# Start-up hand-over of the weight-split counters between the Vector, Scalar and Pool engines

A Trainium2 kernel in raw Bass, reviewed for correctness before it was run.

## The reference

~~~python
import math
import jax, jax.numpy as jnp
from jax import lax
import numpy as np
D_MODEL = 2048
BATCH = 1
SEQ = 512
DEPTH = 1
CHUNK = 64
Q_BLOCK = 128
HEAD_DIM = 128
N_FOX_HEADS = 8
N_SB_HEADS = 8
D_FOX = N_FOX_HEADS * HEAD_DIM
D_SB = N_SB_HEADS * HEAD_DIM
D_MIX = D_FOX + D_SB
D_IN = 4 * D_FOX + 3 * D_SB + N_FOX_HEADS
N_KEYS = 128
N_EXPERTS = N_KEYS * N_KEYS
PEER_HEADS = 8
PEER_TOPK = 16
PEER_DKEY = 256
PEER_HALF = PEER_DKEY // 2
PEER_TOK_BLOCK = 128
EPS = 1e-6
kernel_name = "fox_stickbreak_peer_hybrid_block"
def rmsnorm(x, g):
    xf = x.astype(jnp.float32)
    r = lax.rsqrt(jnp.mean(xf * xf, axis=-1, keepdims=True) + EPS)
    return (xf * r).astype(x.dtype) * g
def fox_block(q_blk, k_ctx, v_ctx, c_q, c_k, t0):
    logits = jnp.einsum('bhqd,bhkd->bhqk', q_blk, k_ctx,
                        preferred_element_type=jnp.float32) * (HEAD_DIM ** -0.5)
    logits = logits + c_q[..., :, None] - c_k[..., None, :]
    tq = t0 + jnp.arange(q_blk.shape[2])
    tk = jnp.arange(k_ctx.shape[2])
    mask = tk[None, :] <= tq[:, None]
    logits = jnp.where(mask, logits, -jnp.inf)
    p = jax.nn.softmax(logits, axis=-1)
    return jnp.einsum('bhqk,bhkd->bhqd', p.astype(v_ctx.dtype), v_ctx)
def stick_breaking_block(q_blk, k_ctx, v_ctx, t0):
    z = jnp.einsum('bhqd,bhkd->bhqk', q_blk, k_ctx,
                   preferred_element_type=jnp.float32) * (HEAD_DIM ** -0.5)
    tq = t0 + jnp.arange(q_blk.shape[2])
    tk = jnp.arange(k_ctx.shape[2])
    mask = tk[None, :] < tq[:, None]
    log_beta = jax.nn.log_sigmoid(z)
    log_1mb = jnp.where(mask, jax.nn.log_sigmoid(-z), 0.0)
    suffix = lax.cumsum(log_1mb, axis=3, reverse=True) - log_1mb
    a = jnp.where(mask, jnp.exp(log_beta + suffix), 0.0)
    return jnp.einsum('bhqk,bhkd->bhqd', a.astype(v_ctx.dtype), v_ctx)
def hybrid_mixer(xn, w_in, b_forget, q_norm_g, k_norm_g, w_out):
    B, S, _ = xn.shape
    proj = xn @ w_in
    def heads(t, n_heads):
        return t.reshape(B, S, n_heads, HEAD_DIM).transpose(0, 2, 1, 3)
    o = 0
    q_f = rmsnorm(heads(proj[..., o:o + D_FOX], N_FOX_HEADS), q_norm_g); o += D_FOX
    k_f = rmsnorm(heads(proj[..., o:o + D_FOX], N_FOX_HEADS), k_norm_g); o += D_FOX
    v_f = heads(proj[..., o:o + D_FOX], N_FOX_HEADS); o += D_FOX
    gate_f = jax.nn.sigmoid(proj[..., o:o + D_FOX]); o += D_FOX
    q_s = heads(proj[..., o:o + D_SB], N_SB_HEADS); o += D_SB
    k_s = heads(proj[..., o:o + D_SB], N_SB_HEADS); o += D_SB
    v_s = heads(proj[..., o:o + D_SB], N_SB_HEADS); o += D_SB
    f_logit = proj[..., o:o + N_FOX_HEADS].astype(jnp.float32) + b_forget
    log_f = jax.nn.log_sigmoid(f_logit)
    c = jnp.cumsum(log_f, axis=1).transpose(0, 2, 1)
    fox_out, sb_out = [], []
    for i in range(S // Q_BLOCK):
        t0 = i * Q_BLOCK
        end = t0 + Q_BLOCK
        fox_out.append(fox_block(q_f[:, :, t0:end], k_f[:, :, :end], v_f[:, :, :end],
                                 c[:, :, t0:end], c[:, :, :end], t0))
        sb_out.append(stick_breaking_block(q_s[:, :, t0:end], k_s[:, :, :end],
                                           v_s[:, :, :end], t0))
    fox = jnp.concatenate(fox_out, axis=2).transpose(0, 2, 1, 3).reshape(B, S, D_FOX)
    sb = jnp.concatenate(sb_out, axis=2).transpose(0, 2, 1, 3).reshape(B, S, D_SB)
    mixed = jnp.concatenate([fox * gate_f, sb], axis=-1)
    return mixed @ w_out
def peer_ffn(xn, w_pq, sub_keys, u, v):
    B, S, D = xn.shape
    T = B * S
    xt = xn.reshape(T, D)
    q = (xt @ w_pq).reshape(T, PEER_HEADS, 2, PEER_HALF)
    s = jnp.einsum('thcd,hcnd->thcn', q, sub_keys,
                   preferred_element_type=jnp.float32)
    s1, i1 = lax.top_k(s[:, :, 0], PEER_TOPK)
    s2, i2 = lax.top_k(s[:, :, 1], PEER_TOPK)
    cand = (s1[..., :, None] + s2[..., None, :]).reshape(T, PEER_HEADS, PEER_TOPK * PEER_TOPK)
    cidx = (i1[..., :, None] * N_KEYS + i2[..., None, :]).reshape(T, PEER_HEADS, PEER_TOPK * PEER_TOPK)
    top_s, pos = lax.top_k(cand, PEER_TOPK)
    idx = jnp.take_along_axis(cidx, pos, axis=-1)
    g = jax.nn.softmax(top_s, axis=-1).astype(xn.dtype)
    n_blk = T // PEER_TOK_BLOCK
    E = PEER_HEADS * PEER_TOPK
    def block(args):
        xb, ib, gb = args
        ub = u[ib]
        h = jax.nn.gelu(jnp.einsum('ted,td->te', ub, xb), approximate=False)
        vb = v[ib]
        return jnp.einsum('te,ted->td', gb * h, vb)
    out = lax.map(block, (xt.reshape(n_blk, PEER_TOK_BLOCK, D),
                          idx.reshape(n_blk, PEER_TOK_BLOCK, E),
                          g.reshape(n_blk, PEER_TOK_BLOCK, E)))
    return out.reshape(B, S, D)
def setup_inputs(seed: int = 0) -> dict:
    key = jax.random.key(seed)
    ks = jax.random.split(key, 14)
    f32 = jnp.float32
    nrm = lambda k, shape, scale: jax.random.normal(k, shape, f32) * scale
    return {
        "x": jax.random.normal(ks[0], (BATCH, SEQ, D_MODEL), f32),
        "attn_norm_g": 1.0 + nrm(ks[1], (DEPTH, D_MODEL), 0.02),
        "w_in": nrm(ks[2], (DEPTH, D_MODEL, D_IN), D_MODEL ** -0.5),
        "b_forget": 3.0 + nrm(ks[3], (DEPTH, N_FOX_HEADS), 0.5),
        "q_norm_g": 1.0 + nrm(ks[4], (DEPTH, HEAD_DIM), 0.02),
        "k_norm_g": 1.0 + nrm(ks[5], (DEPTH, HEAD_DIM), 0.02),
        "w_out": nrm(ks[6], (DEPTH, D_MIX, D_MODEL), D_MIX ** -0.5),
        "ffn_norm_g": 1.0 + nrm(ks[7], (DEPTH, D_MODEL), 0.02),
        "w_peer_q": nrm(ks[8], (DEPTH, D_MODEL, PEER_HEADS * PEER_DKEY), D_MODEL ** -0.5),
        "peer_sub_keys": nrm(ks[9], (DEPTH, PEER_HEADS, 2, N_KEYS, PEER_HALF), PEER_HALF ** -0.5),
        "peer_u": nrm(ks[10], (DEPTH, N_EXPERTS, D_MODEL), D_MODEL ** -0.5),
        "peer_v": nrm(ks[11], (DEPTH, N_EXPERTS, D_MODEL), PEER_HEADS ** -0.5),
    }
def reference(x, attn_norm_g, w_in, b_forget, q_norm_g, k_norm_g, w_out,
              ffn_norm_g, w_peer_q, peer_sub_keys, peer_u, peer_v):
    h = x
    for l in range(DEPTH):
        xn = rmsnorm(h, attn_norm_g[l])
        h = h + hybrid_mixer(xn, w_in[l], b_forget[l], q_norm_g[l], k_norm_g[l], w_out[l])
        hn = rmsnorm(h, ffn_norm_g[l])
        h = h + peer_ffn(hn, w_peer_q[l], peer_sub_keys[l], peer_u[l], peer_v[l])
    return h
_drawn_inputs = setup_inputs
def setup_inputs(seed=0):
    import zlib
    import numpy as np
    out = dict(_drawn_inputs(seed))
    spreads = {}
    factors = {'q_norm_g': 7.606, 'k_norm_g': 6.608}
    for name, (base, spread) in spreads.items():
        noise = np.random.default_rng([zlib.crc32(name.encode()), seed]).standard_normal(out[name].shape)
        drawn = base * np.exp(spread * noise) if base else spread * noise
        out[name] = __import__('jax').numpy.asarray(drawn.astype(out[name].dtype))
    for name, factor in factors.items():
        out[name] = (out[name] * factor).astype(out[name].dtype)
    return out
~~~

## The kernel before

This version failed with a semaphore race:

~~~text
SemaphoreRace: Pool (I-943) increments semaphore 112:lo_done from 1 to 2 and is not ordered after SP (I-64)'s wait for it >= 1, which can be met by DVE (I-4599) (incremented it to 1) and also by this update: on hardware the wait may pass after either.
~~~

Parts that the change does not touch are left out, as marked.

~~~python
from contextlib import ExitStack
import concourse.bass as bass
from concourse import mybir
F32 = mybir.dt.float32
F32R = mybir.dt.float32r
BF16 = mybir.dt.bfloat16
U32 = mybir.dt.uint32
ALU = mybir.AluOpType
ACT = mybir.ActivationFunctionType
AX = mybir.AxisListType
P = 128
T = 512
D = 2048
TB = T // P
KC = D // P
HD = 128
NFOX = 8
NSB = 8
HEADS = NFOX + NSB
PH = 8
TOPK = 16
NKEYS = 128
GRP = 4
NGRP = NKEYS // GRP
CH = D // 512
LAG = 17
DB = TB - 1
TD = DB * P
PT = 32
PB = 16
UT = TD - PT - PB
FULL = UT // 32
PQ = P // PT
NMAIN = NGRP - LAG
GT = 32
NGC = TD // GT
GATE_FROM = 16
GATE_STEP = 2
GATE_UNITS = DB * 32 // GATE_STEP
GATE_PARTS = (2, 5)
LOOK_ORDER = (2, 0, 1, 3)
LOOK_AT = {1: GATE_FROM, 3: GATE_FROM + 38}
TURN_AT = (13, GATE_FROM + 12, GATE_FROM + 28)
PAIR_TURN = GATE_FROM + 40
GM = 6
SLOTS = PH * TOPK
PN = SLOTS // PQ
ACT_ROWS = [_b for _b in range(0, (TD - PT - PB) // 4, 2 * GATE_STEP)]
assert GATE_STEP == 2
QB = P // PB
NB = SLOTS // QB
DOT_UNITS = sorted([8, 9, 11, 12, 13, 14, 15] + list(range(20, 39)) + list(range(21, 38, 3)) +
# ... lines 53 to 55 left out
EPS = 1e-6
SQ_ACT = (0, 2, 3)
SCALE = float(HD) ** -0.5
LOWEST = -3.0e38
MASKED = -1.0e30
N_FOX = 1
N_SB = N_FOX + 4 * NFOX
N_OUT = N_SB + 3 * NSB
N_PQ = N_OUT + CH * (HEADS // 4)
N_PRO = N_PQ + 2 * PH
N_MAIN = N_PRO + GRP * LAG
N_TAIL = N_MAIN + 2 * GRP * NMAIN
N_END = N_TAIL + GRP * LAG
N_PROUNITS = GRP * LAG
LO_DVE = N_PRO + 4
assert N_PQ % 2 == 1 and (LO_DVE - N_PQ) % 2 == 0
assert GATE_STEP * GATE_UNITS == DB * 32 and GATE_FROM + GATE_UNITS < N_PROUNITS - 2
M_PQ = N_OUT
M_PRO = M_PQ + 2 * PH
M_MAIN = M_PRO + GRP * LAG
ROW_BUFS = 3
TURN_AHEAD = 3
FC = 40
TAIL_SETS = [(0,)] + [(_r, _r + 1) for _r in range(1, LAG, 2)]
SET_START = [sum(CH * len(_q) for _q in TAIL_SETS[:_n]) for _n in range(len(TAIL_SETS))]
TAIL_UNITS = [(_n, _c, _r) for _n, _q in enumerate(TAIL_SETS) for _c in range(CH) for _r in _q]
assert LAG % 2 == 1 and len(TAIL_UNITS) == GRP * LAG
SLOT_COUNTS = [GM - (_r % 5 == 4) for _r in range(NMAIN)]
# ... lines 84 to 86 left out
GROUP_SLOTS = []
# ... lines 88 to 91 left out
V_ORDER = [0, *range(LAG, NGRP), *range(1, LAG)]
def group_loads(r):
    return r + 1 + 1 + max(0, r - NMAIN)
FOX_OFF = [P * i * (i + 1) // 2 for i in range(TB + 1)]
COL_OFF = [0]
for _j in range(TB):
    COL_OFF.append(COL_OFF[-1] + P * (TB - _j))
TRI = FOX_OFF[TB]
SPLIT_COLS = TB - 1
SP_COLS = COL_OFF[SPLIT_COLS]
def build(nc, x, attn_g, w_f, w_in, b_forget, q_g, k_g, w_out, ffn_g, ffn_row, w_pq, sub_keys, u, v, u_rows,
          v_rows, out):
    ctx = ExitStack()
    with ctx:
        def sb(name, shape, dt=F32):
            return ctx.enter_context(nc.sbuf_tensor(name, shape, dt))
        def sem(name):
            return ctx.enter_context(nc.semaphore(name))
        gate_dram = nc.dram_tensor("gate_scratch", [NGRP, P, NGC, GRP * GT], F32, kind="Internal").ap()
        act_dram = nc.dram_tensor("act_scratch", [NKEYS, P, UT], F32, kind="Internal").ap()
        pair_dram = nc.dram_tensor("pair_scratch", [PB, D], F32, kind="Internal").ap()
        acc_dram = nc.dram_tensor("acc_scratch", [P, DB, D], F32, kind="Internal").ap()
# ... lines 114 to 202 left out
        psum = ctx.enter_context(nc.psum_tensor("bank", [P, 8 * 512], F32))
# ... lines 204 to 206 left out
        TURN_BANKS = [banks[b] for b in (6, 7, 0, 1, 2, 3)]
        CHUNK_BANKS = [[banks[6], banks[7], banks[4], banks[5]], banks[0:4]]
        GATE_BANKS = [banks[6], banks[7], banks[3], banks[1]]
        DENSE_BANKS = [banks[5:8], banks[0:3]]
# ... lines 211 to 223 left out
        hi_done = sem("hi_done")
        lo_done = sem("lo_done")
        unit_done = sem("unit_done")
        freed = [sem(f"gemm_freed{s}") for s in range(2)]
# ... lines 228 to 320 left out
        def load(sp, k, src, i=0, stride=0):
# ... lines 322 to 324 left out
            else:
                sp.wait_ge(lo_done, k - 1 + stride * i)
            sp.dma_start(raw[s][:], src).then_inc(raw_loaded[s], 16)
        def split_hi(act, k, i=0, stride=0):
# ... lines 329 to 332 left out
            nc.scalar.activation(wh[s][:], raw[s][:], ACT.Copy).then_inc(hi_done, 1)
        def split_lo(pool, k, i=0, stride=0):
            s = k % 2
            pool.wait_ge(hi_done, k + 1 + stride * i)
            nc.gpsimd.tensor_tensor(wl[s][:], raw[s][:], wh[s][:].bitcast(F32),
                                    ALU.subtract).then_inc(lo_done, 1)
        def gemm(pe, k, m, i=0, stride=0, mstride=0, width=T, between=None, pair=gemm_bank):
            s, b = k % 2, m % 2
            w_h = wh[s][:].rearrange("p (c e) -> p c e", e=P)
            w_l = wl[s][:].rearrange("p (c e) -> p c e", e=P)
            pe.wait_ge(lo_done, k + 1 + stride * i)
            if not (isinstance(i, int) and m + mstride * i < 2):
                pe.wait_ge(freed[b], m // 2 + (mstride // 2) * i)
# ... lines 346 to 355 left out
        def chunk_unit(pe, k, set_, first, final, a_hi, a_lo, prev, i=0, stride=0, each=False, by_block=False):
            s = k % 2
            w_h = wh[s][:].rearrange("p (e n) -> p e n", e=GRP)
            w_l = wl[s][:].rearrange("p (e n) -> p e n", e=GRP)
            pe.wait_ge(lo_done, k + 1 + stride * i)
            order = [(e, tb) for tb in range(len(set_)) for e in range(GRP)] if by_block else \
                [(e, tb) for e in range(GRP) for tb in range(len(set_))]
# ... lines 363 to 413 left out
        def norm_gemm(pe, k, m, z):
# ... lines 415 to 424 left out
            for c in range(TURN_AHEAD):
                turn_chunk(pe, z, c, range(DB, TB))
            pe.wait_ge(lo_done, k + 1)
            if m >= 2:
                pe.wait_ge(freed[b], m // 2)
# ... lines 430 to 450 left out
            return 2 * GROUP_SLOTS[r].start + second * len(GROUP_SLOTS[r]) + j
        def tail_weights(buf, r, j=None):
            q = (r + 1) // 2
            first = 8 * (q % 2) + 4 * (r - TAIL_SETS[q][0])
            if j is None:
                return buf[:, first:first + GRP, 0:TD].rearrange("p e (c t) -> p e c t", t=GT)
            return buf[:, first + j, 0:TD]
        def wait_from(eng, s, n):
            if not zero(n):
                eng.wait_ge(s, n)
        def evacuated(eng, m, i=0, ms=0):
            eng.wait_ge(freed[m % 2], m // 2 + 1 + (ms // 2) * i)
        def fox_at(buf, i):
            return buf[:, FOX_OFF[i]:FOX_OFF[i + 1]]
        def col_at(buf, j):
            return buf[:, COL_OFF[j]:COL_OFF[j + 1]]
        def mixed_at(h):
            if isinstance(h, int):
                return mixed[:, h * T:(h + 1) * T]
            return mixed[:, bass.ds(h * T, T)]
        @block.sync
        def _(sp):
            for tb in range(TB):
                sp.dma_start(acc[:, tb, :], x[tb * P:(tb + 1) * P, :]).then_inc(x_loaded[tb], 16)
            sp.dma_start(raw[0][:, 0:KC * PH], w_f).then_inc(raw_loaded[0], 16)
            sp.dma_start(gains[:, 0, :], attn_g).then_inc(const_loaded, 16)
            sp.dma_start(gains[:, 1, :], ffn_g).then_inc(const_loaded, 16)
            sp.dma_start(qk_gain[:, 0:1], q_g).then_inc(const_loaded, 16)
            sp.dma_start(qk_gain[:, 1:2], k_g).then_inc(const_loaded, 16)
            sp.dma_start(bf[:], b_forget).then_inc(const_loaded, 16)
            for n in (1, 2):
                load(sp, n, w_in[n - 1])
            with sp.Fori(0, (N_OUT - 3) // 2) as i:
                for k in (3, 4):
                    load(sp, k, w_in[i * 2 + k - 1], i, 2)
            load(sp, N_OUT, w_out[0])
            load(sp, N_OUT + 1, w_out[1])
            load(sp, N_OUT + 2, w_out[2])
            load(sp, N_OUT + 3, w_out[3])
            for tb in range(TB):
                sp.wait_ge(mix_lo, tb + 1)
                sp.dma_start(acc[:, tb, :], x[tb * P:(tb + 1) * P, :]).then_inc(x_loaded[tb], 16)
            sp.dma_start(x_tok, ffn_row.partition_broadcast(P)).then_inc(gain_loaded, 16)
            with sp.Fori(0, 6) as i:
                for k in (4, 5):
                    load(sp, N_OUT + k, w_out[i * 2 + k], i, 2)
            load(sp, N_PQ, w_pq[0])
            load(sp, N_PQ + 1, w_pq[1])
            load(sp, N_PQ + 2, w_pq[2])
            sp.wait_ge(chunk_out, 8 + 16)
            sp.dma_start(acc_dram, acc[:, 0:DB, :]).then_inc(acc_stored, 16)
            sp.wait_ge(xl_done, 32)
            sp.dma_start(keysT, sub_keys).then_inc(keys_loaded, 16)
            load(sp, N_PQ + 3, w_pq[3])
            sp.wait_ge(acc_stored, 16)
            sp.wait_ge(pair_scaled, 1)
            for q in range(PQ):
                sp.dma_start(pair_x[q * PT:(q + 1) * PT], rows[DB - 1][P - PT:P]).then_inc(pair_ready, 16)
            sp.dma_start(pair_dram, rows[DB - 1][P - PT - PB:P - PT]).then_inc(side_stored, 16)
            with sp.Fori(1, (2 * PH - 2) // 2) as i:
                for k in (2, 3):
                    load(sp, N_PQ + k, w_pq[i * 2 + k], i, 2)
            load(sp, N_PRO, u[0])
            load(sp, N_PRO + 1, u[1])
            def store_h(et, m, slot, i=0, ms=0):
                evacuated(sp, m, i, ms)
                sp.dma_start(act_dram[et], h_out[slot]).then_inc(h_stored[slot], 16)
            sp.sem_inc(gate_stored, 16)
            for s in range(2):
                sp.sem_inc(h_stored[s], 16)
            for k in range(N_PROUNITS - 1):
                load(sp, N_PRO + k + 2, u[k + 2])
                if k:
                    store_h(k - 1, M_PRO + k - 1, (k - 1) % 2)
                if k == 9:
                    sp.wait_ge(all_chosen, 1)
                    for q in range(QB):
                        sp.dma_start(pb_idx[q * PB:(q + 1) * PB],
                                     p_all[P - PT - PB:P - PT, q * NB:(q + 1) * NB]).then_inc(side_chosen, 16)
                if k == DOT_UNITS[PN - 1] + 1:
                    sp.wait_ge(pair_used, PN)
                    sp.wait_ge(side_stored, 16)
                    for q in range(QB):
                        sp.dma_start(pair_x[q * PB:(q + 1) * PB], pair_dram).then_inc(side_ready, 16)
                if k == DOT_UNITS[-1] + 3:
                    sp.wait_ge(pair_act, 2)
                    sp.wait_ge(side_one, 1)
                    for q in range(QB):
                        sp.dma_start(p_h[P - PT - PB:P - PT, q * NB:(q + 1) * NB],
                                     pb_dots[q * PB:(q + 1) * PB]).then_inc(side_back, 16)
                if k == DOT_UNITS[-1] + 5:
                    sp.wait_ge(pair_used, PN + NB)
                    sp.dma_start(acc[:, 0:DB, :], acc_dram).then_inc(acc_back, 16)
                for q in range(NGC):
                    if k == GATE_FROM + 1 + (8 * q + 7) // GATE_STEP:
                        sp.wait_ge(gate_out, 8 * q + 8 + len(GATE_BANKS))
                        sp.dma_start(gate_chunks[q], gate_piece.rearrange("p (g n) -> p g n", g=NGRP)
                                     ).then_inc(gate_stored, 16)
            def load_acts(r):
                for s in range(2):
                    sp.wait_ge(h_stored[s], V_ORDER[r] * 32 + 48)
                sp.dma_start(h_grp.rearrange("p (e t) -> p e t", e=GRP)[:, :, 0:UT],
                             act_groups[V_ORDER[r]]).then_inc(grp_loaded, 16)
            def load_gates(group):
                sp.dma_start(g_grp, gate_groups[group]).then_inc(grp_loaded, 16)
            sp.wait_ge(gate_stored, 16 * NGC + 16)
            sp.wait_ge(choice_done, 1)
            load(sp, N_MAIN + 1, u[N_PROUNITS + 1])
            load_acts(0)
            load_gates(V_ORDER[0])
            for k in (N_PROUNITS - 2, N_PROUNITS - 1):
                store_h(k, M_PRO + k, k % 2)
            def main_sp(g, v_units, v_next, last):
                for k in range(8):
                    kk = k + 2
                    if kk < 4:
                        src = u[g * 4 + (GRP * LAG + kk)]
                    elif kk < 8:
                        src = v[v_units + (kk - 4)]
                    elif not last:
                        src = u[g * 4 + (GRP * (LAG + 1) + kk - 8)]
                    else:
                        src = v[v_next + (kk - 8)]
                    load(sp, N_MAIN + kk, src, g, 8)
                    if k == 2:
                        sp.wait_ge(w_lo, g + 1)
                        load_gates(g + LAG)
            main_sp(0, CH * V_ORDER[0], None, False)
            with sp.Fori(1, NMAIN - 1) as g:
                main_sp(g, g * 4 + CH * (LAG - 1), None, False)
            main_sp(NMAIN - 1, CH * V_ORDER[NMAIN - 1], CH * V_ORDER[NMAIN], True)
            def load_group(r):
                sp.wait_ge(w_gated, NMAIN + r)
                load_acts(NMAIN + r)
                sp.wait_ge(w_lo, NMAIN + r)
                load_gates(V_ORDER[NMAIN + r])
            def load_tail(n):
                if n < GRP * LAG:
                    _, c, r = TAIL_UNITS[n]
                    load(sp, N_TAIL + n, v[CH * V_ORDER[NMAIN + r] + c])
            for q, members in enumerate(TAIL_SETS):
                for i in range(CH * len(members)):
                    if i == 0 and 2 * q + 1 < LAG:
                        load_group(2 * q + 1)
                    if i == (3 if q == 0 else 4) and 2 * q + 2 < LAG:
                        load_group(2 * q + 2)
                    load_tail(SET_START[q] + i + 2)
            out_t = out.rearrange("(b p) d -> p b d", p=P)
            added = 24 + 3 * 4 * (NMAIN + len(TAIL_SETS) - 1)
            for c in range(CH - 1):
                sp.wait_ge(chunk_out, added + 3 * (c + 1))
                sp.dma_start(out_t[:, 0:DB, c * 512:(c + 1) * 512],
                             acc[:, 0:DB, c * 512:(c + 1) * 512]).then_inc(y_stored, 16)
            sp.wait_ge(gather_used, 2 * SLOTS)
            sp.dma_start(out_t[:, DB, :], acc[:, DB, :]).then_inc(y_stored, 16)
            for tb in range(DB):
                sp.wait_ge(chunk_out, added + 3 * (CH - 1) + tb + 1)
                sp.dma_start(out_t[:, tb, (CH - 1) * 512:D],
                             acc[:, tb, (CH - 1) * 512:D]).then_inc(y_stored, 16)
            sp.wait_ge(y_stored, 16 * (CH + DB))
        @block.gpsimd
        def _(pool):
            nc.gpsimd.memset(ones[:], 1.0)
            nc.gpsimd.memset(neg_ones, -1.0)
            nc.gpsimd.memset(ident[:], 0.0)
            nc.gpsimd.memset(fox_mask, 0.0)
            nc.gpsimd.memset(eps[:], EPS)
            nc.gpsimd.memset(minus, -1.0)
            nc.gpsimd.memset(zeros, 0.0).then_inc(const_base, 1)
            pool.wait_ge(const_base, 1)
            nc.gpsimd.iota(iota128[:], [[1, P]], base=0, channel_multiplier=0,
                           allow_small_or_imprecise_dtypes=True)
            nc.gpsimd.iota(iota16[:], [[1, TOPK]], base=0, channel_multiplier=0,
                           allow_small_or_imprecise_dtypes=True)
            nc.gpsimd.affine_select(out=neg_tri, in_=neg_ones, compare_op=ALU.is_ge, fill=0.0,
                                    base=0, pattern=[[-1, P]], channel_multiplier=1)
            nc.gpsimd.affine_select(out=strict, in_=ones[:], compare_op=ALU.is_gt, fill=0.0,
                                    base=0, pattern=[[1, P]], channel_multiplier=-1)
            nc.gpsimd.affine_select(out=sb_mask, in_=fox_mask, compare_op=ALU.is_gt, fill=MASKED,
                                    base=0, pattern=[[1, P]], channel_multiplier=-1)
            nc.gpsimd.affine_select(out=ident[:], in_=ident[:], compare_op=ALU.not_equal, fill=1.0,
                                    base=0, pattern=[[-1, P]], channel_multiplier=1).then_inc(const_base, 1)
            pool.wait_ge(const_base, 2)
            nc.gpsimd.affine_select(out=fox_mask, in_=fox_mask, compare_op=ALU.is_ge, fill=MASKED,
                                    base=0, pattern=[[-1, P]], channel_multiplier=1)
            nc.gpsimd.tensor_copy(ident_b, ident[:]).then_inc(const_ready, 1)
            nc.gpsimd.tensor_copy(neg_tri_r, neg_tri).then_inc(decay_ready, 1)
            nc.gpsimd.tensor_copy(neg_ones_r, neg_ones).then_inc(decay_ready, 1)
            nc.gpsimd.tensor_copy(cl, zeros[0:96 + PH])
            nc.gpsimd.tensor_copy(cr, zeros[0:96 + PH]).then_inc(const_base, 1)
            pool.wait_ge(const_base, 3)
            for q in (32, 96):
                nc.gpsimd.tensor_copy(cl[q:q + PH], minus[q:q + PH]).then_inc(decay_ready, 1)
            for q in (0, 64):
                nc.gpsimd.tensor_scalar(cr[q:q + PH], minus[q:q + PH], -1.0, None,
                                        ALU.mult).then_inc(decay_ready, 1)
            pool.wait_ge(decay_ready, 6)
            pool.wait_ge(hi_done, 1)
            pool.wait_ge(raw_loaded[1], 16)
            nc.gpsimd.tensor_copy(wh[1][:], raw[1][:]).then_inc(hi_done, 1)
            split_lo(pool, 1)
            with pool.Fori(0, (N_PQ - 1) // 2) as i:
                split_lo(pool, 2, i, 2)
                split_lo(pool, 3, i, 2)
            pool.wait_ge(row_scaled, 2 * TB + 1)
            pool.wait_ge(last_scaled, 2)
            split_lo(pool, N_PQ + 1)
            with pool.Fori(0, (LO_DVE - N_PQ - 2) // 2) as i:
                split_lo(pool, N_PQ + 2, i, 2)
                split_lo(pool, N_PQ + 3, i, 2)
            pool.wait_ge(acc_stored, 16)
            pool.wait_ge(pair_chosen, PQ)
            for j in range(PN + NB):
                if j >= 2:
                    pool.wait_ge(pair_used, j - 1)
                if j == PN:
                    pool.wait_ge(side_chosen, 16 * QB)
                mine = p_idx[:, j:j + 1] if j < PN else pb_idx[:, j - PN:j - PN + 1]
                nc.gpsimd.indirect_dma_start(
                    out=pair_rows[j % 2], out_offset=None, in_=u_rows,
                    in_offset=bass.IndirectOffsetOnAxis(ap=mine, axis=0)
                ).then_inc(pair_gathered[j % 2], 16)
            pool.wait_ge(gate_stored, 16 * NGC + 16)
            pool.wait_ge(choice_done, 1)
            nc.gpsimd.memset(h_grp.rearrange("p (e t) -> p e t", e=GRP)[:, :, UT:TD], 1.0).then_inc(ones_set, 1)
            pool.wait_ge(chosen_done, 1)
            def gather(table, slot, n):
                if n >= ROW_BUFS:
                    pool.wait_ge(gather_used, n - ROW_BUFS + 1)
                nc.gpsimd.indirect_dma_start(
                    out=rows_g[n % ROW_BUFS], out_offset=None, in_=table,
                    in_offset=bass.IndirectOffsetOnAxis(ap=g_idx[:, slot:slot + 1], axis=0)
                ).then_inc(gathered[n % ROW_BUFS], 16)
            for r in range(len(GROUP_SLOTS)):
                for j, slot in enumerate(GROUP_SLOTS[r]):
                    gather(u_rows, slot, turn_of(r, j, False))
                for j, slot in enumerate(GROUP_SLOTS[r]):
                    gather(v_rows, slot, turn_of(r, j, True))
        @block.scalar
        def _(act):
            act.wait_ge(const_base, 1)
            nc.scalar.activation(warm[:], eps[:], ACT.Sqrt)
            act.wait_ge(const_ready, 1)
            def root_act(tb):
                nc.scalar.activation(stat[:, 4 + tb:5 + tb], stat[:, tb:tb + 1], ACT.Sqrt,
                                     bias=eps[:, 0:1], scale=1.0 / D).then_inc(root_done, 1)
            for n, tb in enumerate(SQ_ACT):
                act.wait_ge(x_loaded[tb], 16)
                if n:
                    act.wait_ge(sumsq_done, n)
                nc.scalar.activation(squares, acc[:, tb, :], ACT.Square,
                                     accum_out=stat[:, tb:tb + 1]).then_inc(sumsq_done, 1)
                act.wait_ge(sumsq_done, n + 1)
                root_act(tb)
                if tb == 0:
                    act.wait_ge(sumsq_side, 1)
                    root_act(1)
            scale_last(act, 0)
            act.wait_ge(raw_loaded[0], 16)
            act.wait_ge(forget_step, 2)
            nc.scalar.activation(forget_w[:, :, 0:PH], raw[0][:, 0:KC * PH].rearrange("p (c e) -> p c e", e=PH),
                                 ACT.Copy).then_inc(hi_done, 1)
            act.wait_ge(const_loaded, 16 * 5)
            for c in range(KC):
                hi_chunk(act, 0, c)
            def forget_act():
                evacuated(act, 0)
                nc.scalar.activation(ftmp, flog, ACT.Abs).then_inc(act_step, 1)
                act.wait_ge(act_step, 1)
                nc.scalar.activation(ftmp, ftmp, ACT.Exp, scale=-1.0).then_inc(act_step, 1)
                act.wait_ge(act_step, 2)
                nc.scalar.activation(ftmp, ftmp, ACT.Ln, bias=ones[0:PH, 0:1]).then_inc(act_step, 1)
            def gate_act(p):
                act.wait_ge(unit_done, p * 4 + 5)
                wait_from(act, mixed_done, p)
                nc.scalar.activation(gT, gemm_bank[0][:], ACT.Exp, scale=-1.0).then_inc(freed[0], 1)
            def exp_act(p):
                wait_from(act, pt_done, p * 4)
                for i in range(TB):
                    act.wait_ge(nmax_done, p * 4 + i + 1)
                    nc.scalar.activation(fox_at(prob, i), banks[i][:, 0:(i + 1) * P], ACT.Exp,
                                         bias=fox_stat[:, i:i + 1],
                                         accum_out=fox_stat[:, 4 + i:5 + i]).then_inc(exp_done, 1)
            def square_act(h, c):
                act.wait_ge(freed[(1 + c) % 2], h * 2 + (1 + c) // 2 + 1)
                wait_from(act, qk_normed, h * 2)
                nc.scalar.activation([q_sq, k_sq][c], [q_raw, k_raw][c], ACT.Square).then_inc(sq_done, 1)
            def value_act(k, i=0, stride=0):
                act.wait_ge(unit_done, k + 1 + stride * i)
                nc.scalar.activation(vT, gemm_bank[k % 2][:], ACT.Copy).then_inc(freed[k % 2], 1)
            def rms_act(h):
                for c, buf in enumerate((q_sq, k_sq)):
                    act.wait_ge(ss_done, h * 2 + c + 1)
                    nc.scalar.activation(buf, banks[c][:], ACT.Sqrt, bias=eps[:, 0:1],
                                         scale=1.0 / HD).then_inc(rms_done, 1)
            def fox_act(h, p):
                if p is not None:
                    gate_act(p)
                split_hi(act, 2, h, 4)
                if p is not None:
                    exp_act(p)
                else:
                    forget_act()
                split_hi(act, 3, h, 4)
                square_act(h, 0)
                split_hi(act, 4, h, 4)
                square_act(h, 1)
                value_act(3, h, 4)
                split_hi(act, 5, h, 4)
                rms_act(h)
            fox_act(0, None)
            fox_act(1, 0)
            with act.Fori(2, NFOX) as h:
                fox_act(h, h - 1)
            def query_act(k, i=0):
                act.wait_ge(unit_done, k + 1 + 6 * i)
                nc.scalar.activation(qn, gemm_bank[k % 2][:], ACT.Copy, scale=SCALE).then_inc(freed[k % 2], 1)
            def softplus_act(s):
                for j in range(TB):
                    act.wait_ge(zt_done, s * 4 + j + 1)
                    nc.scalar.activation(col_at(prob, j), banks[j][:, 0:(TB - j) * P],
                                         ACT.Abs).then_inc(abs_done, 1)
                act.wait_ge(abs_done, s * 4 + 4)
                nc.scalar.activation(prob, prob, ACT.Exp, scale=-1.0).then_inc(ln_step, 1)
                act.wait_ge(ln_step, s * 2 + 1)
                nc.scalar.activation(prob, prob, ACT.Ln, bias=ones[:, 0:1]).then_inc(ln_step, 1)
                for j in range(SPLIT_COLS):
                    act.wait_ge(sp_done, s * 8 + 2 * j + 2)
                    nc.scalar.activation(col_at(sp_hi, j), col_at(sp_, j), ACT.Copy).then_inc(sp_hi_done, 1)
            def weight_act(s):
                for j in range(TB):
                    act.wait_ge(tri_done, s * 4 + j + 1)
                    nc.scalar.activation(col_at(probT, j), banks[j][:, 0:(TB - j) * P],
                                         ACT.Exp).then_inc(at_done, 1)
            def stick_pair_act(i, peeled):
                for r in range(2):
                    k = N_SB + 3 * r
                    s = i * 2 + r
                    if peeled and r == 0:
                        gate_act(NFOX - 1)
                        split_hi(act, k + 1)
                        exp_act(NFOX - 1)
                        query_act(k)
                        split_hi(act, k + 2)
                        split_hi(act, k + 3)
                    else:
                        value_act(k - 1, i, 6)
                        split_hi(act, k + 1, i, 6)
                        softplus_act(s - 1)
                        query_act(k, i)
                        split_hi(act, k + 2, i, 6)
                        weight_act(s - 1)
                        split_hi(act, k + 3, i, 6)
            stick_pair_act(0, True)
            with act.Fori(1, NSB // 2) as i:
                stick_pair_act(i, False)
            softplus_act(NSB - 1)
            value_act(N_OUT - 1)
            act.wait_ge(unit_done, N_OUT)
            def mix_split(k):
                act.wait_ge(mixed_done, 4 * k + 4)
                nc.scalar.activation(xh[:, 4 * k:4 * k + 4, :].rearrange("p a b -> p (a b)"),
                                     mixed[:, k * D:(k + 1) * D], ACT.Copy).then_inc(mix_hi, 1)
            mix_split(0)
            weight_act(NSB - 1)
            for k in (1, 2, 3):
                mix_split(k)
            def chunk_square(c, tb):
                act.wait_ge(chunk_out, 8 + 4 * c + tb + 1)
                if c or tb:
                    act.wait_ge(sumsq_done, len(SQ_ACT) + 4 * c + tb)
                nc.scalar.activation(squares[:, 512:1024], acc[:, tb, c * 512:(c + 1) * 512], ACT.Square,
                                     accum_out=part[:, tb, c:c + 1]).then_inc(sumsq_done, 1)
            for n in range(N_PQ - N_OUT):
                split_hi(act, N_OUT + n + 1)
                if n in (5, 9, 13):
                    for tb in range(TB):
                        chunk_square(n // 4 - 1, tb)
            nc.scalar.activation(warm[:], eps[:], ACT.Sqrt)
            for tb in range(TB):
                chunk_square(CH - 1, tb)
                act.wait_ge(sumsq_total, tb + 1)
                root_act(tb)
            scale_last(act, 1)
            for c in range(KC):
                hi_chunk(act, 1, c)
                if c == 5:
                    split_hi(act, N_PQ + 1)
            def query_out(k, m, i=0):
                act.wait_ge(unit_done, k + 1 + 2 * i)
                nc.scalar.activation(qp[(m - M_PQ) % 2], gemm_bank[m % 2][:],
                                     ACT.Copy).then_inc(freed[m % 2], 1)
            def query_slot(j, i, first):
                if not first:
                    act.wait_ge(score_done, 2 * i + j - 1)
                query_out(N_PQ + j, M_PQ + j, i)
            query_slot(0, 0, True)
            split_hi(act, N_PQ + 2)
            query_slot(1, 0, True)
            with act.Fori(1, PH) as i:
                for j in (0, 1):
# ... lines 852 to 937 left out
        def _(dve):
            dve.wait_ge(const_ready, 1)
            def lo(k):
                dve.wait_ge(hi_done, k + 1)
                nc.vector.tensor_tensor(wl[k % 2][:], raw[k % 2][:], wh[k % 2][:].bitcast(F32),
                                        ALU.subtract).then_inc(lo_done, 1)
            nc.vector.tensor_copy(wh[0][:, 0:512], zeros).then_inc(forget_step, 1)
            nc.vector.tensor_copy(wh[0][:, 512:KC * FC], zeros[:, 0:KC * FC - 512]).then_inc(forget_step, 1)
# ... lines 946 to 955 left out
            nc.vector.tensor_tensor(forget_w[:, :, 32:32 + PH],
                                    raw[0][:, 0:KC * PH].rearrange("p (c e) -> p c e", e=PH),
                                    forget_w[:, :, 0:PH].bitcast(F32), ALU.subtract).then_inc(lo_done, 1)
            dve.wait_ge(const_loaded, 16 * 5)
            nc.vector.tensor_scalar(qk_gain[:, 2:3], qk_gain[:, 0:1], SCALE, None, ALU.mult)
# ... lines 961 to 1215 left out
            def hot(b):
# ... lines 1217 to 1237 left out
                last.then_inc(hot_done, 1)
            dve.wait_ge(lo_done, LO_DVE)
            def pair_index():
                chosen = slots[DB - 1][P - PT:P]
# ... lines 1242 to 1715 left out
_INS = ["x", "attn_g", "w_f", "w_in", "b_forget", "q_g", "k_g", "w_out", "ffn_g", "ffn_row", "w_pq",
        "sub_keys", "u", "v", "u_rows", "v_rows"]
def kernel(x, attn_norm_g, w_in, b_forget, q_norm_g, k_norm_g, w_out, ffn_norm_g, w_peer_q,
# ... lines 1719 to 1757 left out
    for name in _INS:
        a = np.ascontiguousarray(data[name])
        arrays[f"in_{name}"] = a
        args.append(nc.dram_tensor(f"in_{name}", a.shape, mybir.dt.from_np(a.dtype), kind="ExternalInput").ap())
    args.append(nc.dram_tensor("out_y", (T, D), F32, kind="ExternalOutput").ap())
# ... lines 1763 to 1767 left out
~~~

## The change

Each weight unit is split into a high part, counted by `hi_done`, and a low part, counted by `lo_done`. Unit 0 (the forget weights) gets its low part on DVE, and Pool takes over from unit 1. Pool now waits for DVE's count before it produces its own first low part. This fixes the order of the first two increments of `lo_done`, so a wait for 1 has only one possible source.

~~~diff
--- before.py
+++ after.py
@@ -647,8 +647,9 @@
             pool.wait_ge(decay_ready, 6)
             pool.wait_ge(hi_done, 1)
             pool.wait_ge(raw_loaded[1], 16)
             nc.gpsimd.tensor_copy(wh[1][:], raw[1][:]).then_inc(hi_done, 1)
+            pool.wait_ge(lo_done, 1)
             split_lo(pool, 1)
             with pool.Fori(0, (N_PQ - 1) // 2) as i:
                 split_lo(pool, 2, i, 2)
                 split_lo(pool, 3, i, 2)
~~~

## The check

The check is the build for the chip, then a run in the instruction-level simulator with its race detector on. The run must end, and the outputs must be finite and agree with the reference within bounds. The ways it can end:

A. it passes
B. a data race: two accesses to the same memory (SBUF, PSUM or DRAM) that nothing orders, a PSUM bank conflict among them
C. a semaphore race: a wait that different increments can meet, or an increment or clear that is not ordered with a wait and can change what the wait sees
D. deadlock or hang: instructions wait on each other for ever, whether the build finds the cycle, the simulator stops, or the run times out
E. NaN or inf turns up in an output or on the way
F. wrong values: finite, but they differ from the reference by more than the check allows
G. a read of memory that was never written or still holds another tile's data, or an access out of bounds
H. the build refuses the kernel: no space, an operand or instruction that the hardware rules do not allow, or a check of the builder such as low-precision accumulation
I. the chip stops the program with an error

## The review, before the run

**`lo_done`, first hand-over.** DVE raises it to 1 with the subtraction into `forget_w[:, :, 32:32 + PH]`. Pool raises it to 2 in `split_lo(pool, 1)`. SP's `load(sp, 2, ...)` waits for 1, and so does PE's `pe.wait_ge(lo_done, k + 1)` for unit 0.

With `pool.wait_ge(lo_done, 1)`, Pool's increment follows DVE's. Any wait for 1 then proves that DVE has read `raw[0]`. SP's wait is still not ordered before Pool's increment, but ordering the two increments is enough.

The old run supports this. Pool's `hi_done` increment to 2 sits behind `pool.wait_ge(hi_done, 1)` in the same form. DVE needs `hi_done` at 1 to read ACT's `forget_w`, and nothing was reported there.

**`lo_done`, later hand-over.** The constants are N_OUT = 57, N_PQ = 73, N_PRO = 89, LO_DVE = 93.
- Pool's first loop makes 36 trips and covers units 2 to 73.
- One further call covers unit 74.
- The second loop makes 9 trips and covers units 75 to 92.
- With DVE's one and Pool's unit 1, the total is 93, which is what `dve.wait_ge(lo_done, LO_DVE)` asks for. Safe.

**Deadlock.** DVE's first increment needs ACT's forget copy, `raw[0]`, and constants that Pool has already signalled. Pool raises `hi_done` to 2 before the new wait. In the old run DVE reached its increment before Pool's. No cycle is visible.

**Buffers.**
- `raw[0]` is reloaded only after `lo_done` reaches 1. DVE's read comes after ACT's, so both are finished.
- PE first reads `wh[1]` and `wl[1]` for unit 1, behind `lo_done` at 2.
- `forget_w` is zero-filled to 640 columns before ACT writes it, by `forget_step`.
- The change touches no shape, dtype, PSUM bank or numeric value.

**`hi_done`, the place that deserves the least trust.** Its increments run ACT to 1 (forget copy), Pool to 2 (`tensor_copy(wh[1][:], raw[1][:])`), then ACT to 3 (`split_hi(act, 2, h, 4)` at h = 0). Pool's own `split_lo(pool, 1)` waits for 2. That wait is unambiguous only if ACT's third increment is ordered after Pool's second.

The visible ACT path from the forget copy to `split_hi(act, 2, ...)` waits for `const_loaded` and the `hi_chunk` turns. It has no wait on `hi_done` or on `lo_done` at 2.

Four lines inside `split_hi` are hidden. The natural content is the slot, the `raw_loaded` wait, and a guarded `unit_done` wait for k - 1, which is 1 here.
- Unit 0 on PE needs only `lo_done` at 1, which is DVE's.
- The reload of `raw[0]` for unit 2 also needs only `lo_done` at 1.

Neither path passes through Pool's copy. If Pool were slow, ACT could raise `hi_done` from 1 to 2. Pool's wait for 2 could then pass with its own copy unfinished. This is the same pattern as the reported fault, with `hi_done` in place of `lo_done` and ACT in place of Pool.

Unit 3 is safe: its split should need `unit_done` at 2, hence `lo_done` at 2, hence Pool.

The old run would not have shown this. ACT's third increment comes only after the whole normalisation and the unit 0 matmuls. Pool's low part of unit 1 needs only a copy and a subtraction, so the run stopped there first. The new wait makes Pool acquire from DVE and releases nothing to ACT, so it does not close this gap. Only a hidden wait, such as one in `split_hi` or `hi_chunk`, or a more lenient detector, would.

**The rest.** Everything after the old stopping point was not exercised by that run, so some chance remains for other faults in the forget path and beyond.

Chances: A 36%, B 5%, C 48%, D 3%, E 1%, F 4%, G 1%, H 1%, I 1%.

Forecast: C

## The result

The version failed with a semaphore race.

~~~text
SemaphoreRace: Activation (I-2262) increments semaphore 111:hi_done from 2 to 3 and is not ordered after Pool (I-944)'s wait for it >= 2, which can be met by Pool (I-941) (incremented it to 2) and also by this update: on hardware the wait may pass after either.
~~~

## The repair

A later version passed the same check. Against the failing version:

~~~diff
--- before.py
+++ after.py
@@ -708,18 +708,19 @@
                     root_act(1)
             scale_last(act, 0)
             act.wait_ge(raw_loaded[0], 16)
             act.wait_ge(forget_step, 2)
             nc.scalar.activation(forget_w[:, :, 0:PH], raw[0][:, 0:KC * PH].rearrange("p (c e) -> p c e", e=PH),
                                  ACT.Copy).then_inc(hi_done, 1)
             act.wait_ge(const_loaded, 16 * 5)
             for c in range(KC):
                 hi_chunk(act, 0, c)
+            act.wait_ge(lo_done, 2)
             def forget_act():
                 evacuated(act, 0)
                 nc.scalar.activation(ftmp, flog, ACT.Abs).then_inc(act_step, 1)
                 act.wait_ge(act_step, 1)
                 nc.scalar.activation(ftmp, ftmp, ACT.Exp, scale=-1.0).then_inc(act_step, 1)
                 act.wait_ge(act_step, 2)
                 nc.scalar.activation(ftmp, ftmp, ACT.Ln, bias=ones[0:PH, 0:1]).then_inc(act_step, 1)
             def gate_act(p):
                 act.wait_ge(unit_done, p * 4 + 5)
~~~

## Why

**The counts.** In the code shown, `hi_done` is one counter raised by two engines. Around the start-up its increments are:
- ACT raises it to 1 with the forget copy into `forget_w[:, :, 0:PH]`.
- Pool raises it to 2 with `nc.gpsimd.tensor_copy(wh[1][:], raw[1][:]).then_inc(hi_done, 1)`.
- ACT raises it to 3 with its next split, `split_hi(act, 2, h, 4)`, the first statement that `fox_act(0, None)` executes.

**The wait.** `split_lo(pool, 1)` contains `pool.wait_ge(hi_done, k + 1 + stride * i)`, which is a wait for 2 when k is 1. It is meant to say that Pool's own copy is complete.

The first increment is ordered, because Pool runs `pool.wait_ge(hi_done, 1)` before its copy. Nothing orders ACT's next increment after Pool's copy or after Pool's wait. With the count at 1, either Pool's copy or ACT's split could make it 2.

This is what the tool says. In the run Pool made it 2 and ACT made it 3, but ACT's update "is not ordered after Pool (I-944)'s wait for it >= 2", so on hardware the wait might pass after either.

**What the change did.** `pool.wait_ge(lo_done, 1)` puts Pool's first `lo_done` increment after DVE's, and the earlier `lo_done` message no longer appears. But it only makes Pool wait for DVE. It gives ACT nothing to wait on, so the same fault in the other counter is untouched. The ACT instruction now named was not reported in the earlier run, which ended at the `lo_done` race.

**The repair.** It is one line, `act.wait_ge(lo_done, 2)`, placed after the `hi_chunk` loop and before any `split_hi` that ACT executes. The chain is:
1. Pool's wait for `hi_done` at 2 passes.
2. Pool's subtraction in `split_lo(pool, 1)` completes and raises `lo_done` to 2.
3. ACT's wait passes.
4. ACT's split of unit 2 raises `hi_done` to 3.

ACT's increment is now ordered after Pool's wait, which is the missing order that the message names.

The new wait is itself unambiguous. DVE's increment makes `lo_done` 1, and the Pool wait kept from this change puts Pool's increment to 2 behind it. The next one, in `split_lo(pool, 2, i, 2)`, needs `hi_done` at 3 on the first trip, and ACT produces that only after the new wait. So the two added waits work together.

There is no cycle. In ACT's code the forget copy comes first and the new wait later. In the code shown, DVE's low part and Pool's copy need nothing later from ACT than that forget copy; some DVE lines before its low part are left out. The passing run agrees.

The line cures the ordering fault; it does not merely hide it. The repair diff holds nothing else. One wait is enough because Pool raises `hi_done` once in the code shown, and the wait sits ahead of ACT's next increment, in the first `fox_act` call; the later version passed with no further ordering added.

**Not settled.** Four lines of `split_hi` are left out, so the exact waits on ACT's old path are not visible; the message shows only that they did not supply the order. A wait by ACT for `hi_done` at 2 in the same place would order the two increments and might also serve; not run.

## On a chip

The counter is truly ambiguous on hardware, but harm is not shown: ACT would have to finish the normalisation and reach its unit 2 split before Pool finished one copy, so that Pool's subtraction started with that copy still in flight. The Trainium skill's "GPSIMD Engine Reference" says each Pool core finishes its own share of one instruction before starting the next, and warns of stale reads across cores; the copy and the subtraction use the same partitions of `wh[1]`, so by that page a wrong value looks unlikely, though the page does not say that a core's own writes have landed in SBUF before its next instruction reads them. This rests on the code and that page; no chip run is shown.

## The review in hindsight

The review was right, and the deciding step was listing the producers of `hi_done` in count order: ACT to 1, Pool to 2, ACT to 3. It then asked what orders the third behind Pool's wait for 2. It found that the visible ACT path "has no wait on `hi_done` or on `lo_done` at 2", and the second of these is the wait the repair adds.

It also explained why the previous run had stopped at `lo_done` first, and so did not take the absence of a `hi_done` report as proof that ACT's third increment was safe.

Its guess at the hidden part of `split_hi` was marked as a guess. The tool's message bears out the conclusion drawn from it: whatever ACT's path waits for, it does not put ACT's third increment after Pool's wait for 2.

## What to carry to other kernels

When a semaphore is raised by more than one engine, write its increments in count order and, for each wait for n, name what keeps each later increment behind all the increments up to n or behind that wait. After mending one such hand-over, do the same for its twin counter: the run stopped at the first race, so its silence about hand-overs it had not yet reached proved nothing. A wait added on one engine orders that engine and whatever later waits on its progress; check that such a chain of waits reaches the engine that makes the later increment.
